# A change to a kernel

A Trainium2 kernel in raw Bass. Each change is traced through the code before it is run; then its result is given, and at the end why.

## The inputs

From the reference program:

~~~python
D_MODEL = 1024
BATCH = 1
SEQ = 512
DEPTH = 1
CHUNK = 64
BAND_PREV = 8
BAND = (BAND_PREV + 1) * CHUNK
REL_CLIP = 256
N_REL = REL_CLIP + CHUNK
W_A = D_MODEL // 2
HEAD_A = 64
H_A = W_A // HEAD_A
W_B = D_MODEL // 2
HEAD_B = 64
H_B = W_B // HEAD_B
DECAY_LORA = 64
A_LORA = 64
GATE_LORA = 128
D_FF = 4 * D_MODEL
ATT_COLS = 3 * W_A
RWKV_COLS = 3 * W_B + DECAY_LORA + A_LORA + GATE_LORA
GATE_COLS = 2 * D_MODEL
IN_COLS = ATT_COLS + RWKV_COLS + GATE_COLS
RMS_EPS = 1e-6
GN_EPS = HEAD_B * 1e-5
NEG_INF = -1e30
DEPTH_2 = 2
N_EVEN = (DEPTH_2 + 1) // 2
N_ODD = DEPTH_2 // 2
MIX_WIDTH = D_MODEL
HALF = MIX_WIDTH // 2
ML_HEADS = 4
ML_HD = HALF // ML_HEADS
ML_CHUNK = 64
FOX_HEADS = 8
FOX_HD = HALF // FOX_HEADS
FOX_QBLOCK = 128
SSM_HEADDIM = 64
SSM_HEADS = HALF // SSM_HEADDIM
SSM_GROUPS = 2
SSM_HPG = SSM_HEADS // SSM_GROUPS
SSM_STATE = 128
SSM_CONV = 4
SSM_CHUNK = 128
SSM_CONV_CH = HALF + 2 * SSM_GROUPS * SSM_STATE
POOL_WINDOWS = (2, 4, 8, 16)
FFN_CONV = 3
def setup_inputs(seed=0):
    out = dict(first_inputs(seed))
    for name, value in second_inputs(seed + 1).items():
        if name != "x":
            out[name + "_2"] = value
    return out
def setup_inputs(seed=0):
    import zlib
    import numpy as np
    out = dict(_drawn_inputs(seed))
    spreads = {}
    factors = {'ev_ml_norm_2': 8.0,
     'od_conv_b_2': 8.0,
     'od_d_skip_2': 8.0,
     'od_ssm_norm_2': 8.0,
     'od_pool_b_2': 8.0,
     'od_pool_scale_2': 2.824,
     'ffn_conv_b_2': 6.562}
    for name, (base, spread) in spreads.items():
        noise = np.random.default_rng([zlib.crc32(name.encode()), seed]).standard_normal(out[name].shape)
        drawn = base * np.exp(spread * noise) if base else spread * noise
        out[name] = __import__('jax').numpy.asarray(drawn.astype(out[name].dtype))
    for name, factor in factors.items():
        out[name] = (out[name] * factor).astype(out[name].dtype)
    return out
~~~

## The kernel

This version passes the check below. Parts that the changes do not touch are left out, as marked.

~~~python
from contextlib import ExitStack
import numpy as np
import concourse.bass as bass
from concourse import mybir
F32 = mybir.dt.float32
F32R = mybir.dt.float32r
BF16 = mybir.dt.bfloat16
I32 = mybir.dt.int32
ALU = mybir.AluOpType
ACT = mybir.ActivationFunctionType
AX_X = mybir.AxisListType.X
P = 128
T = 512
NT = T // P
D = 1024
KD = D // P
# ... lines 17 to 19 left out
HD = 64
# ... lines 21 to 27 left out
RMS_EPS = 1e-6
LN_EPS = 1e-5
GN_EPS = HD * 1e-5
# ... lines 31 to 47 left out
    at, out = 0, {}
# ... lines 49 to 52 left out
class Signal:
    def __init__(self, sem):
        self.sem, self.base = sem, 0
    def at(self, n):
        return self.base + n
    def close(self, n):
        self.base += n
class Chain:
    def __init__(self, sem):
        self.sem, self.n = sem, 0
    def link(self, eng, ins):
        self.n += 1
        ins.then_inc(self.sem, 1)
        eng.wait_ge(self.sem, self.n)
class Weights:
    def __init__(self, raw, split, landed, high_done, low_done, unit_used, source, n_units):
        self.raw, self.split, self.landed, self.source, self.n_units = raw, split, landed, source, n_units
        self.high_done, self.low_done, self.unit_used = high_done, low_done, unit_used
        self.block, self.loaded, self.highs, self.lows, self.used = 0, 0, 0, 0, 0
# ... lines 72 to 78 left out
    def free(self, ins, signal=None, n=0):
# ... lines 80 to 112 left out
def network(nc, x_t, vectors, constants, rel_rev, stream, bias_line, out_t, upto=None):
    n_units = stream.shape[0]
    ctx = ExitStack()
    with ctx:
        def sb(name, shape, dt=F32):
            return ctx.enter_context(nc.sbuf_tensor(name, shape, dt))
        def sem(name):
            return ctx.enter_context(nc.semaphore(name))
# ... lines 121 to 138 left out
        ones = sb("ones", [P, T])
        col = sb("col", [P, 128])
# ... lines 141 to 144 left out
        ps = ctx.enter_context(nc.psum_tensor("ps", [P, 8, T], F32))
        def v(name, i=0, n=1, rows=P):
            a = vec_cols[name][0] + i
            return vec[0:rows, a:a + n]
        def c(name, i=0, n=None, rows=P):
            a, m = con_cols[name]
            return con[0:rows, a + i:a + i + (m if n is None else n)]
        ident = c("ident")
        eps_of = {RMS_EPS: c("eps", 0, 1), LN_EPS: c("eps", 1, 1), GN_EPS: c("eps", 2, 1)}
        one = ones[:, 0:1]
        dve_chain = Chain(sem("dve_chain"))
        act_chain = Chain(sem("act_chain"))
        pool_chain = Chain(sem("pool_chain"))
        inputs_landed = sem("inputs_landed")
        wts = Weights(raw_units, split_units, [sem(f"unit_landed_{i}") for i in range(RING)], sem("unit_high"),
                      sem("unit_low"), sem("unit_used"), stream, n_units)
        tile_ready = Signal(sem("tile_ready"))
# ... lines 162 to 167 stand in the diff
        high_out = Signal(sem("high_out"))
        low_out = Signal(sem("low_out"))
        pe_out = Signal(sem("pe_out"))
        pe_out2 = Signal(sem("pe_out2"))
        pe_out3 = Signal(sem("pe_out3"))
        dma_out = Signal(sem("dma_out"))
        V, S, TE, G = nc.vector, nc.scalar, nc.tensor, nc.gpsimd
        def bank(b, a=0, n=T, rows=slice(0, P)):
            return ps[rows, b, a:a + n]
        def tok(k, c0, n=P):
            return slice(c0 * P, c0 * P + n)
        def half(hh):
            return slice(HD * (hh % 2), HD * (hh % 2) + HD)
# ... lines 181 to 194 left out
        def weight_programs(block, act=True):
            @block.sync
            def _(sp):
                wts.load(sp)
            @block.gpsimd
            def _(pool):
                wts.subtract_low(pool, G)
            if act:
                @block.scalar
                def _(a):
                    wts.round_high(a, S)
        def of(t):
            return lambda half, k: t[:, half, k, :]
        def split_tiles(src, dst):
            with nc.Block() as block:
                @block.scalar
                def _(act):
                    for t in range(KD):
                        S.activation(dst[:, 0, t, :], src(t), ACT.Copy).then_inc(high_out.sem, 1)
                @block.vector
                def _(dve):
                    for t in range(0, KD, 2):
                        dve.wait_ge(high_out.sem, high_out.at(t + 1))
                        V.tensor_tensor(dst[:, 1, t, :], src(t), dst[:, 0, t, :].bitcast(F32), ALU.subtract)
                @block.gpsimd
                def _(pool):
                    for t in range(1, KD, 2):
# ... lines 222 to 233 stand in the diff
                return eng.tensor_tensor(split[:, 1, t, :], final(t), split[:, 0, t, :].bitcast(F32), ALU.subtract)
            with nc.Block() as block:
# ... lines 236 to 264 stand in the diff
                        if split is not None:
                            S.activation(split[:, 0, t, :], final(t), ACT.Identity,
                                         bias=0.0 if bias is None else bias(t)).then_inc(high_out.sem, 1)
                        if bias is not None:
                            S.activation(out(t), out(t), ACT.Identity, bias=bias(t)).then_inc(act_out2.sem, 1)
# ... lines 270 to 295 stand in the diff
                            subtract(V, n)
                if add_to is not None or split is not None:
                    @block.gpsimd
                    def _(pool):
                        if add_to is not None:
                            for t in range(1, KD, 2):
                                pool.wait_ge(dve_out2.sem, dve_out2.at(t + 1))
                                G.tensor_tensor(add_to(t), add_to(t), scaled(t), ALU.add).then_inc(pe_out2.sem, 1)
                        if split is not None:
                            for n in range(KD - 3):
# ... lines 306 to 319 stand in the diff
        def xt(t):
            return x[:, t, :]
        def wt(a):
            return lambda t: w[:, a + t, :]
        def to_token_major(jobs, scaled=None):
            n_banks = 4 * len(jobs)
            with nc.Block() as block:
                @block.tensor
                def _(pe):
                    for n in range(n_banks):
                        src = jobs[n // 4][0]
                        if n >= 4:
                            pe.wait_ge(tile_read.sem, tile_read.at(n - 3))
                        for t in range(4):
                            ins = TE.transpose(bank(n % 4, t * P, P), w[:, src + t, tok(0, n % 4)], ident)
                        ins.then_inc(tile_ready.sem, 1)
# ... lines 336 to 352 left out
        def split_rows(dve, rows, n, tile, j, rest, rounded):
            left, part = w[0:n, rest, :], w[0:n, rounded, 0:256].bitcast(BF16)
            src = rows
            for k in range(3):
# ... lines 357 to 361 left out
                src = left
        def one_hot(hd, n):
            return one_head[0:PARTS, hd:hd + 1].to_broadcast([PARTS, n])
        def attention(kind, q0, k0, vt0, out0, tmp, parts=None, f_cols=None, bias0=None):
# ... lines 366 to 373 left out
            sums, negs, lows = (col[:, a:a + n_items] for a in (64, 96, 48))
# ... lines 375 to 383 left out
            with nc.Block() as block:
                @block.tensor
                def _(pe):
# ... lines 387 to 415 left out
                    def values(n):
# ... lines 417 to 522 left out
                def _(act):
                    wts.round_high(act, S)
                @block.gpsimd
                def _(pool):
                    wts.subtract_low(pool, G)
# ... lines 528 to 543 left out
                def _(dve):
                    line = w[0:HEADS, 1:3, :].rearrange("p a t -> p (a t)")
                    V.memset(ones[:, :], 1.0)
                    dve_chain.link(dve, V.memset(line, 0.0))
                    dve.wait_ge(inputs_landed, 64)
                    V.tensor_copy(line[:, REL_CLIP:REL_CLIP + BAND_BIAS], w[0:HEADS, 0, 0:BAND_BIAS])
                    V.tensor_copy(line[:, 0:REL_CLIP],
                                  w[0:HEADS, 0, 0:1].to_broadcast([HEADS, REL_CLIP])).then_inc(dve_out.sem, 1)
# ... lines 552 to 555 left out
                def _(dve):
                    V.tensor_copy(ident_h[:, :], ident)
                    V.tensor_copy(diag_qk_h[:, :], c("diag_qk"))
                    V.tensor_copy(diag_st_h[:, :], c("diag_st"))
                    dve_chain.link(dve, V.memset(one_head[:, :], 0.0))
                    for k in range(3):
                        r = slice(32 * k, 32 * k + HEADS)
                        V.tensor_copy(one_head[r, :], con[r, con_cols["ident"][0] + 32 * k:con_cols["ident"][0] + 32 * k + HEADS])
                    dve_chain.link(dve, V.memset(w[HD:P, 20:28, T - HD:T], NEG))
        YB, YA = 0, 4
        Q1 = 8
        def stage_qkv():
            u0 = wts.block // UNIT
            with nc.Block() as block:
                @block.tensor
                def _(pe):
                    product(pe, 12, KD, of(xs))
                weight_programs(block, act=False)
                @block.scalar
                def _(act):
                    for m in range(12):
                        wts.round_high(act, S, u0 + m + SPLIT)
                        act.wait_ge(tile_ready.sem, tile_ready.at(m + 1))
                        S.activation(w[:, Q1 + m, :], bank(m % 4), ACT.Copy,
                                     scale=HD ** -0.5 if m < 4 else 1.0).then_inc(tile_read.sem, 1)
            tile_ready.close(12)
            tile_read.close(12)
        def stage_rwkv_in():
# ... lines 584 to 587 left out
            with nc.Block() as block:
                @block.tensor
                def _(pe):
                    product(pe, 14, KD, of(xs))
                weight_programs(block, act=False)
                @block.scalar
                def _(act):
                    act.wait_ge(dve_out2.sem, dve_out2.at(1))
                    for m in range(14):
                        wts.round_high(act, S, u0 + m + SPLIT)
                        act.wait_ge(tile_ready.sem, tile_ready.at(m + 1))
                        if m >= 2:
                            act.wait_ge(dve_out.sem, dve_out.at(m - 1))
                        S.activation(pads[m % 2][:, 1:T + 1], bank(m % 4), ACT.Copy).then_inc(tile_read.sem, 1)
                @block.vector
                def _(dve):
                    V.memset(pads[0][:, 0:1], 0.0)
                    V.memset(pads[1][:, 0:1], 0.0).then_inc(dve_out2.sem, 1)
                    dve.wait_ge(dve_out2.sem, dve_out2.at(1))
                    for m in range(14):
# ... lines 608 to 611 left out
                        V.scalar_tensor_tensor(mixed, mixed, v("shift_mu", m), p[:, 1:T + 1], ALU.mult,
                                               ALU.add).then_inc(dve_out.sem, 1)
            tile_ready.close(14)
            tile_read.close(14)
            dve_out.close(14)
            dve_out2.close(1)
# ... lines 618 to 626 stand in the diff
                        act.wait_ge(tile_ready.sem, tile_ready.at(3 * t + 1))
                        S.activation(w[:, LW + t, :], bank(0), ACT.Sigmoid, bias=v("w0", t)).then_inc(tile_read.sem, 1)
                        act.wait_ge(tile_ready.sem, tile_ready.at(3 * t + 2))
# ... lines 630 to 638 stand in the diff
                    for t in range(4):
                        if t >= 1:
                            pe.wait_ge(tile_read.sem, tile_read.at(3 * t - 2))
                        TE.matmul(bank(0), v("w2a2", t * P, P)[0:HD], w[0:HD, CW, :], start=True,
# ... lines 643 to 645 left out
                        TE.matmul(bank(1), v("w2a2", t * P, P)[HD:P], w[HD:P, CW, :], start=True,
                                  stop=True).then_inc(tile_ready.sem, 1)
                        if t >= 1:
                            pe.wait_ge(tile_read.sem, tile_read.at(3 * t))
# ... lines 650 to 669 stand in the diff
                        dve.wait_ge(tile_read.sem, tile_read.at(3 * t + 2))
                        tmp = w[:, BO + t, :]
                        dve_chain.link(dve, V.tensor_scalar(tmp, a, -1.0, v("k_a", t), ALU.add, ALU.mult))
                        dve_chain.link(dve, V.scalar_tensor_tensor(kt, tmp, 1.0, kt, ALU.add, ALU.mult))
                        V.scalar_tensor_tensor(tmp, w[:, R + t, :], v("r_k", t), kt, ALU.mult,
                                               ALU.mult).then_inc(dve_out2.sem, 1)
                        dve_chain.link(dve, V.tensor_scalar(lw, lw, -float(np.exp(-0.5)), None, ALU.mult))
                        for ch in range(NT):
                            s = slice(ch * P, (ch + 1) * P)
                            dve_chain.link(dve, V.tensor_tensor_scan(cm[:, s], ones[:, 0:P], lw[:, s], 0.0,
                                                                     ALU.mult, ALU.add))
# ... lines 681 to 703 stand in the diff
                    for t in range(4):
                        act.wait_ge(dve_out.sem, dve_out.at(t + 1))
                        e = w[:, EE + t, :]
                        S.activation(e, e, ACT.Exp).then_inc(act_out.sem, 1)
                    for t in range(4):
                        act.wait_ge(dve_out2.sem, dve_out2.at(t + 1))
                        e, cm = w[:, EE + t, :], w[:, CM + t, :]
                        S.activation(e, cm, ACT.Exp, scale=-1.0).then_inc(act_out.sem, 1)
                        act_chain.link(act, S.activation(cm, cm, ACT.Exp))
                        S.activation(col[:, 32 + 4 * t:36 + 4 * t], cm[:, P - 1::P], ACT.Copy).then_inc(act_out2.sem, 1)
                    act.wait_ge(dve_out2.sem, dve_out2.at(4))
                    S.activation(col[:, 16:32], col[:, 16:32], ACT.Exp).then_inc(act_out2.sem, 1)
                @block.vector
                def _(dve):
# ... lines 718 to 722 left out
                    for t in range(4):
                        kk = w[:, KK + t, :]
                        dve.wait_ge(act_out.sem, act_out.at(t + 1))
                        dve_chain.link(dve, V.scalar_tensor_tensor(w[:, AT + t, :], kk, -1.0, w[:, EE + t, :],
                                                                   ALU.mult, ALU.mult))
                        V.tensor_tensor(kk, kk, w[:, AA + t, :], ALU.mult).then_inc(dve_out2.sem, 1)
                    dve.wait_ge(dve_out2.sem, dve_out2.at(4))
                    for t in range(4):
                        e = w[:, EE + t, :]
                        dve.wait_ge(act_out.sem, act_out.at(5 + t))
                        V.tensor_tensor(w[:, KK + t, :], w[:, KK + t, :], e, ALU.mult)
                        V.tensor_tensor(w[:, K + t, :], w[:, K + t, :], e, ALU.mult)
                        dve.wait_ge(act_out2.sem, act_out2.at(t + 1))
# ... lines 736 to 743 left out
        def stage_rwkv_chunks():
# ... lines 745 to 777 left out
                def _(dve):
                    V.memset(w[:, N4[0]:N4[0] + 4, :], 0.0)
                    V.memset(w[:, N4[1]:N4[1] + 4, :], 0.0)
                    dve_chain.link(dve, V.memset(z, 0.0))
            with nc.Block() as block:
# ... lines 783 to 870 left out
                def _(dve):
                    def first(g, ch):
# ... lines 873 to 889 left out
                    def add_u(l):
                        def step(g, ch):
# ... lines 892 to 894 left out
                            V.tensor_tensor(w[:, UU[g], :], w[:, UU[g], :], bank(4 * g + 2),
                                            ALU.add).then_inc(dve_s[g].sem, 1)
# ... lines 897 to 914 left out
                def _(act):
# ... lines 916 to 933 left out
                    def output(g, ch):
                        wait_pe(act, g, ch, PE_YZ)
                        S.activation(w[:, YB + 2 * g:YB + 2 * g + 2, cols(ch)],
                                     bank(4 * g + 2, 0, 256).rearrange("p (a t) -> p a t", a=2),
                                     ACT.Copy).then_inc(act_s[g].sem, 1)
                    for ch in range(NT):
                        for step in (token_major, inverse, right_side, taken_up, output):
                            for g in range(2):
                                step(g, ch)
            for g in range(2):
                pe_s[g].close(PE_YZ * NT)
# ... lines 945 to 951 stand in the diff
                def _(dve):
                    for t in range(4):
                        y = w[:, YB + t, :]
                        dve_chain.link(dve, V.tensor_tensor(y, y, w[:, BO + t, :], ALU.add))
                        dve_chain.link(dve, V.tensor_tensor(y, y, w[:, GG + t, :], ALU.mult))
        def stage_merge():
# ... lines 958 to 961 left out
            with nc.Block() as block:
# ... lines 963 to 975 left out
                def _(act):
# ... lines 977 to 979 left out
                    for m in range(KD):
                        for j in range(2):
# ... lines 982 to 986 left out
                            S.activation(w[:, GA + 2 * (m % 2) + j, :], bank(n % 8),
                                         ACT.Sigmoid, bias=v("gate_bias", 8 * j + m)).then_inc(tile_read.sem, 1)
# ... lines 989 to 1011 left out
        def stage_linear(n_k, src, mode, out=None):
            with nc.Block() as block:
                @block.tensor
                def _(pe):
                    product(pe, KD, n_k, src)
# ... lines 1017 to 1036 left out
                def _(pe):
                    product(pe, n_tiles, KD, of(xs))
# ... lines 1039 to 1052 left out
                def _(dve):
                    for m in range(n_tiles):
                        r, q = w[:, RL + m % 2, :], w[:, SQ + m % 2, :]
                        dve.wait_ge(tile_read.sem, tile_read.at(m + 1))
                        V.tensor_tensor(q, r, r, ALU.mult).then_inc(dve_out.sem, 1)
                        dve.wait_ge(high_out.sem, high_out.at(m + 1))
                        dve_chain.link(dve, V.tensor_tensor(hidden1[:, 1, m, :], q,
                                                            hidden1[:, 0, m, :].bitcast(F32), ALU.subtract))
# ... lines 1061 to 1067 left out
        def stage_even_in():
            scale = {0: float(P) ** -0.5, 4: HD ** -0.5}
# ... lines 1070 to 1072 left out
                def _(pe):
                    product(pe, 28, KD, of(xs))
                    for j, (a, n) in enumerate(((0, 4), (4, 4), (8, 8))):
                        for k in range(KD):
                            g = v("ev_gates", 16 * k + a, n)
                            ins = TE.matmul(ps[0:n, 4 + j, :], g, xt(k), start=(k == 0), stop=(k == KD - 1))
                        ins.then_inc(pe_out.sem, 1)
# ... lines 1080 to 1101 left out
                def _(act):
                    wts.round_high(act, S)
                    for j, n in ((1, 4), (2, 8)):
                        tmp = w[0:n, ROWS + j + 3, :]
                        act.wait_ge(dve_out.sem, dve_out.at(j))
                        act_chain.link(act, S.activation(tmp, tmp, ACT.Exp, scale=-1.0))
                        S.activation(tmp, tmp, ACT.Ln, bias=ones[0:n, 0:1]).then_inc(act_out.sem, 1)
# ... lines 1109 to 1115 left out
                def _(pe):
                    for i in range(NT):
                        ins = TE.matmul(bank(0, 4 * i, 4), w[0:4, ROWS + 1, tok(0, i)], c("ident", 0, 4, rows=4),
                                        start=True, stop=True)
                    ins.then_inc(tile_ready.sem, 1)
                @block.vector
                def _(dve):
                    dve.wait_ge(tile_ready.sem, tile_ready.at(1))
                    dve_chain.link(dve, V.tensor_copy(col[:, 16:32], bank(0, 0, 16)))
                    dve_chain.link(dve, V.memset(w[:, ML_PARTS:ML_PARTS + 2, :], 0.0))
                    for n, first, tile in ((4, (ROWS + 1, ROWS), ML_PARTS), (8, (ROWS + 2, ROWS + 3), FORGET_PARTS)):
                        for j in range(2):
                            split_rows(dve, w[0:n, first[j], :], n, tile, j, ROWS + 6, ROWS + 7)
# ... lines 1129 to 1132 left out
                def _(act):
                    for t in range(4):
                        S.activation(w[:, 12 + t, :], w[:, 12 + t, :], ACT.Sigmoid).then_inc(act_out.sem, 1)
                @block.vector
                def _(dve):
                    for t in range(4):
                        dve.wait_ge(act_out.sem, act_out.at(t + 1))
                        V.tensor_tensor(w[:, HM + t, :], w[:, HM + t, :], w[:, 12 + t, :], ALU.mult)
            act_out.close(4)
        def stage_conv_ffn_up(layer):
            y0 = 2 * FF2
            u0 = wts.block // UNIT
            with nc.Block() as block:
                @block.tensor
                def _(pe):
                    product(pe, 2 * FF2, KD, of(xs))
# ... lines 1149 to 1153 left out
                def _(act):
                    def gate(j):
                        act.wait_ge(tile_read.sem, tile_read.at(2 * j + 2))
                        S.activation(w[:, y0 + 4 + j % 2, :], w[:, y0 + (2 * j + 1) % 4, :], ACT.Sigmoid
                                     ).then_inc(act_out2.sem, 1)
                        act.wait_ge(dve_out.sem, dve_out.at(j + 1))
                        S.activation(hidden2[:, 0, j, :], w[:, y0 + 2 * j % 4, :], ACT.Copy).then_inc(high_out.sem, 1)
                    for m in range(2 * FF2):
                        wts.round_high(act, S, u0 + m + SPLIT)
                        act.wait_ge(tile_ready.sem, tile_ready.at(m + 1))
                        if m >= 4:
                            act.wait_ge(dve_out2.sem, dve_out2.at((m - 4) // 2 + 1))
                        S.activation(w[:, y0 + m % 4, :], bank(m % 4), ACT.Identity, scale=taps(m)[2],
                                     bias=v("ffn_b", layer * 44 + (m % 2) * FF2 + m // 2)).then_inc(act_out.sem, 1)
# ... lines 1168 to 1171 left out
                def _(dve):
                    def conv(m):
                        y, b = w[:, y0 + m % 4, :], bank(m % 4)
                        dve.wait_ge(act_out.sem, act_out.at(m + 1))
                        dve_chain.link(dve, V.scalar_tensor_tensor(y[:, 1:T], b[:, 0:T - 1], taps(m)[1], y[:, 1:T],
                                                                   ALU.mult, ALU.add))
                        V.scalar_tensor_tensor(y[:, 2:T], b[:, 0:T - 2], taps(m)[0], y[:, 2:T], ALU.mult,
                                               ALU.add).then_inc(tile_read.sem, 1)
                    def join(j):
                        act_gate = w[:, y0 + 4 + j % 2, :]
                        value = w[:, y0 + 2 * j % 4, :]
                        dve.wait_ge(act_out2.sem, act_out2.at(j + 1))
# ... lines 1184 to 1186 left out
                        V.tensor_tensor(hidden2[:, 1, j, :], value, hidden2[:, 0, j, :].bitcast(F32),
                                        ALU.subtract).then_inc(dve_out2.sem, 1)
# ... lines 1189 to 1195 left out
            act_out.close(2 * FF2)
            act_out2.close(FF2)
            dve_out.close(FF2)
# ... lines 1199 to 1205 stand in the diff
        XTK, YS, PO = 16, 20, 24
        def stage_odd_in():
            y0 = 46
            u0 = wts.block // UNIT
            with nc.Block() as block:
                @block.tensor
                def _(pe):
                    product(pe, 16, KD, of(xs))
                    for k in range(KD):
                        ins = TE.matmul(ps[0:8, 4, :], v("od_dt", 8 * k, 8), xt(k), start=(k == 0), stop=(k == KD - 1))
                    ins.then_inc(pe_out.sem, 1)
                weight_programs(block, act=False)
                @block.scalar
                def _(act):
                    for m in range(16):
# ... lines 1221 to 1224 left out
                        S.activation(w[:, m, :], bank(m % 4), ACT.Identity, scale=v("conv_w", 24 + m - 4),
                                     bias=v("conv_b", m - 4)).then_inc(act_out.sem, 1)
                        act.wait_ge(tile_read.sem, tile_read.at(m + 1))
                        S.activation(w[:, y0 + m % 2, :], w[:, m, :], ACT.Sigmoid).then_inc(act_out2.sem, 1)
                    wts.round_high(act, S)
                @block.vector
                def _(dve):
                    for m in range(16):
                        y, b = w[:, m, :], bank(m % 4)
                        dve.wait_ge(tile_ready.sem, tile_ready.at(m + 1))
                        if 4 <= m < 12:
                            dve.wait_ge(act_out.sem, act_out.at(m - 3))
# ... lines 1237 to 1242 left out
                            dve.wait_ge(act_out2.sem, act_out2.at(m - 3))
# ... lines 1244 to 1251 left out
            with nc.Block() as block:
                @block.vector
                def _(dve):
                    dve.wait_ge(pe_out.sem, pe_out.at(1))
# ... lines 1256 to 1265 left out
                def _(act):
                    act_chain.link(act, S.activation(col[0:8, 8:9], v("a_log", rows=8), ACT.Exp))
                    act.wait_ge(dve_out.sem, dve_out.at(1))
                    act_chain.link(act, S.activation(tmp, tmp, ACT.Exp, scale=-1.0))
                    S.activation(tmp, tmp, ACT.Ln, bias=ones[0:8, 0:1]).then_inc(act_out.sem, 1)
# ... lines 1271 to 1275 left out
                def _(pe):
                    for i in range(NT):
                        ins = TE.matmul(bank(0, 8 * i, 8), w[0:8, ROWS2, tok(0, i)], c("ident", 0, 8, rows=8),
                                        start=True, stop=True)
                    ins.then_inc(tile_ready.sem, 1)
                @block.vector
                def _(dve):
                    dve.wait_ge(tile_ready.sem, tile_ready.at(1))
                    dve_chain.link(dve, V.tensor_copy(col[:, 16:48], bank(0, 0, 32)))
                    dve_chain.link(dve, V.memset(w[:, SSD_PARTS, :], 0.0))
                    for j in range(2):
                        split_rows(dve, w[0:8, ROWS2 + 2 + j, :], 8, SSD_PARTS, j, ROWS2 + 5, ROWS2 + 1)
            tile_ready.close(1)
        def stage_ssd():
# ... lines 1290 to 1293 left out
            with nc.Block() as block:
                @block.tensor
                def _(pe):
# ... lines 1297 to 1312 left out
                    def values(n):
# ... lines 1314 to 1325 left out
                def _(act):
                    for n, (g, j, hh) in enumerate(items):
                        wd = T - j * P
                        act.wait_ge(tile_ready.sem, tile_ready.at(n + 1))
                        if n >= 2:
                            act.wait_ge(dve_out.sem, dve_out.at(n - 1))
                        S.activation(e[n % 2][:, 0:wd], bank(2 + n % 2, 0, wd), ACT.Exp).then_inc(act_out.sem, 1)
                    for t in range(4):
                        S.activation(w[:, 32 + t, :], w[:, ZG + t, :], ACT.Sigmoid).then_inc(act_out2.sem, 1)
                @block.vector
                def _(dve):
                    for n, (g, j, hh) in enumerate(items):
                        wd = T - j * P
                        dve.wait_ge(act_out.sem, act_out.at(n + 1))
                        if n >= 2:
                            dve.wait_ge(pe_out.sem, pe_out.at(n - 1))
                        V.tensor_tensor(m_[n % 2][:, 0:wd], bank((n // 4) % 2, 0, wd), e[n % 2][:, 0:wd],
                                        ALU.mult).then_inc(dve_out.sem, 1)
                    dve.wait_ge(pe_out.sem, pe_out.at(n_items))
                    for t in range(4):
# ... lines 1346 to 1348 left out
                        dve.wait_ge(act_out2.sem, act_out2.at(t + 1))
# ... lines 1350 to 1356 left out
        def stage_pool():
            with nc.Block() as block:
                @block.vector
                def _(dve):
                    for g, win in enumerate(WINDOWS):
                        u = w[:, PL + g, :]
                        a, b = w[:, PO + g, :], w[:, 28 + g, :]
                        src, s = u, 1
                        while s < win:
# ... lines 1366 to 1368 left out
                            src, s = dst, 2 * s
# ... lines 1370 to 1372 left out
                        V.tensor_tensor(a, src, u, ALU.subtract).then_inc(dve_out.sem, 1)
# ... lines 1374 to 1379 left out
                def _(pe):
                    for g in range(4):
                        pe.wait_ge(dve_out.sem, dve_out.at(g + 1))
                        TE.matmul(bank(g), v("pool_w", g * P, P), w[:, PO + g, :], start=True,
                                  stop=True).then_inc(tile_ready.sem, 1)
            dve_out.close(4)
            tile_ready.close(4)
        def stage_store():
            with nc.Block() as block:
                @block.sync
                def _(sp):
# ... lines 1391 to 1397 stand in the diff
            ("norm1", lambda: norm(xt, tiles8, D, RMS_EPS, lambda t: v("pre_mix_g", t), wt(40), all_d, sq0=30,
                                   split=xs)),
            ("qkv", stage_qkv),
# ... lines 1401 to 1406 left out
            ("mix_split", lambda: split_tiles(wt(0), mix_split)),
            ("merge", stage_merge),
            ("w_out", lambda: stage_linear(KD, of(merged_split), "copy", wt(0))),
            ("post_mix", lambda: norm(wt(0), tiles8, D, RMS_EPS, lambda t: v("post_mix_g", t), None, all_d,
                                      add_to=xt, sq0=8)),
            ("pre_ffn", lambda: norm(xt, tiles8, D, RMS_EPS, lambda t: v("pre_ffn_g", t), wt(20), all_d, sq0=8,
                                     split=xs)),
            ("up_a", stage_relu2_up),
            ("down_a", lambda: stage_linear(FF1 // 2, of(hidden1), "copy", wt(36))),
            ("up_b", stage_relu2_up),
            ("down_b", lambda: stage_linear(FF1 // 2, of(hidden1), "add", wt(36))),
            ("post_ffn", lambda: norm(wt(36), tiles8, D, RMS_EPS, lambda t: v("post_ffn_g", t), None, all_d,
                                      add_to=xt, sq0=0, split=xs)),
            ("even_in", stage_even_in),
            ("ml_tok", lambda: to_token_major([(8, 36), (24, 40)])),
# ... lines 1422 to 1428 stand in the diff
            ("even_out", lambda: stage_linear(KD, of(even_split), "residual")),
            ("ln1_0", lambda: layer_norm("ln1", 0, xs)),
            ("ffn_up_0", lambda: stage_conv_ffn_up(0)),
# ... lines 1432 to 1434 left out
            ("x_tok", lambda: to_token_major([(XS, XTK)], scaled=lambda i: col[:, 16 + 8 * i:24 + 8 * i])),
            ("ssd", stage_ssd),
            ("ssm_norm", lambda: norm(wt(YS), [[0, 1, 2, 3]], HALF, LN_EPS, lambda t: v("ssm_norm", t), wt(YS),
                                      all_d, sq0=28)),
            ("pool", stage_pool),
            ("odd_split", lambda: split_tiles(wt(YS), odd_split)),
# ... lines 1441 to 1478 left out
        at, k = cols[name]
# ... lines 1480 to 1518 left out
        at, k = cols[name]
# ... lines 1520 to 1556 left out
~~~

## The check

Each version is built for the chip and then run in the instruction-level simulator with its race detector on. The run must end, and the outputs must be finite and agree with the reference within bounds. A version can fail by a data race, a semaphore race, a deadlock, NaN or inf, wrong values, a read of memory that it has not written, or a refusal by the build. The simulator fills memory that was never written with NaN and refuses most reads of bytes that still belong to an earlier tile.

## Change 1, to the kernel above

~~~diff
--- before.py
+++ after.py
@@ -162,6 +162,7 @@
         tile_read = Signal(sem("tile_read"))
         act_out = Signal(sem("act_out"))
         act_out2 = Signal(sem("act_out2"))
+        act_out3 = Signal(sem("act_out3"))
         dve_out = Signal(sem("dve_out"))
         dve_out2 = Signal(sem("dve_out2"))
         dve_out3 = Signal(sem("dve_out3"))
@@ -222,12 +223,30 @@
                         pool.wait_ge(high_out.sem, high_out.at(t + 1))
                         G.tensor_tensor(dst[:, 1, t, :], src(t), dst[:, 0, t, :].bitcast(F32), ALU.subtract)
             high_out.close(KD)
-        def norm(src, groups, mean_of, eps, gain, out, sums, centre=False, bias=None, add_to=None, sq0=0,
-                 factor0=None, split=None):
+        def token_sums(b, n_cols, member, tile, group, first):
+            for i in range(NT):
+                at = (group * NT + i) * n_cols
+                ins = TE.matmul(bank(b, at, n_cols), tile[:, i * P:(i + 1) * P], member, start=first and i == 0,
+                                stop=True, skip_group_check=True)
+            return ins
+        def spread(b, values, n_cols, group):
+            for i in range(NT):
+                for m in range(n_cols):
+                    at = (group * NT + i) * n_cols + m
+                    n = P // n_cols
+                    ins = TE.matmul(bank(b, i * P, P, slice(m * n, (m + 1) * n)),
+                                    values[:, at:at + 1].to_broadcast([P, n]), ident, start=True, stop=True)
+            return ins
+        all_features = ones[:, 0:1]
+        by_head = c("same_head")[:, 0::HD]
+        def norm(src, groups, mean_of, eps, gain, out, member, centre=False, bias=None, add_to=None, sq0=0,
+                 split=None):
             n_g = len(groups)
             order = [(g, t) for g, ts in enumerate(groups) for t in ts]
             size = len(groups[0])
-            factor0 = sq0 + 8 if factor0 is None else factor0
+            nm = member.shape[-1]
+            n_stat = n_g * NT * nm
+            means, factors = col[:, 0:n_stat], col[:, 32:32 + n_stat]
             scaled = wt(sq0) if add_to is not None else out
             final = add_to if add_to is not None else out
             def subtract(eng, t):
@@ -236,29 +255,31 @@
                 @block.tensor
                 def _(pe):
                     if centre:
-                        for g, ts in enumerate(groups):
-                            for i, t in enumerate(ts):
-                                ins = TE.matmul(bank(g % 4), sums, src(t), start=(i == 0), stop=(i == size - 1))
-                            ins.then_inc(pe_out.sem, 1)
-                    for g, ts in enumerate(groups):
-                        for i, t in enumerate(ts):
-                            pe.wait_ge(act_out.sem, act_out.at(g * size + i + 1))
-                            ins = TE.matmul(bank(4 + g % 4), sums, w[:, sq0 + g * size + i, :],
-                                            start=(i == 0), stop=(i == size - 1))
-                        ins.then_inc(tile_ready.sem, 1)
+                        for n, (g, t) in enumerate(order):
+                            ins = token_sums(4, nm, member, src(t), g, n == 0)
+                        ins.then_inc(pe_out.sem, 1)
+                        pe.wait_ge(dve_out3.sem, dve_out3.at(1))
+                        for g in range(n_g):
+                            spread(g, means, nm, g).then_inc(pe_out.sem, 1)
+                    for n, (g, t) in enumerate(order):
+                        pe.wait_ge(act_out.sem, act_out.at(n + 1))
+                        ins = token_sums(0, nm, member, w[:, sq0 + n, :], g, n == 0)
+                    ins.then_inc(tile_ready.sem, 1)
+                    pe.wait_ge(dve_out3.sem, dve_out3.at(centre + 1))
+                    for g in range(n_g):
+                        spread(4 + g, factors, nm, g).then_inc(tile_ready.sem, 1)
                 @block.scalar
                 def _(act):
                     for n, (g, t) in enumerate(order):
                         if centre:
                             act.wait_ge(dve_out.sem, dve_out.at(n + 1))
                         S.activation(w[:, sq0 + n, :], src(t), ACT.Square).then_inc(act_out.sem, 1)
-                    for g in range(n_g):
-                        act.wait_ge(tile_ready.sem, tile_ready.at(g + 1))
-                        S.activation(w[:, factor0 + g, :], bank(4 + g % 4), ACT.Sqrt, scale=1.0 / mean_of,
-                                     bias=eps_of[eps]).then_inc(act_out2.sem, 1)
+                    act.wait_ge(tile_ready.sem, tile_ready.at(1))
+                    S.activation(factors, bank(0, 0, n_stat), ACT.Sqrt, scale=1.0 / mean_of,
+                                 bias=eps_of[eps]).then_inc(act_out2.sem, 1)
                     for n, (g, t) in enumerate(order):
                         if add_to is not None and split is not None:
-                            sig = (dve_out3, pe_out2)[t % 2]
+                            sig = (low_out, pe_out2)[t % 2]
                             act.wait_ge(sig.sem, sig.at(t // 2 + 1))
                         elif bias is not None or split is not None:
                             act.wait_ge(dve_out2.sem, dve_out2.at(n + 1))
@@ -270,26 +291,30 @@
                 def wait_halves(eng, n):
                     eng.wait_ge(high_out.sem, high_out.at(n + 1))
                     if bias is not None:
-                        eng.wait_ge(act_out2.sem, act_out2.at(n_g + n + 1))
+                        eng.wait_ge(act_out2.sem, act_out2.at(n + 2))
                 @block.vector
                 def _(dve):
                     if centre:
+                        dve.wait_ge(pe_out.sem, pe_out.at(1))
+                        V.tensor_scalar(means, bank(4, 0, n_stat), 1.0 / mean_of, None,
+                                        ALU.mult).then_inc(dve_out3.sem, 1)
                         for g, ts in enumerate(groups):
-                            dve.wait_ge(pe_out.sem, pe_out.at(g + 1))
+                            dve.wait_ge(pe_out.sem, pe_out.at(g + 2))
                             for t in ts:
-                                V.scalar_tensor_tensor(src(t), bank(g % 4), -1.0 / mean_of, src(t), ALU.mult,
+                                V.scalar_tensor_tensor(src(t), bank(g), -1.0, src(t), ALU.mult,
                                                        ALU.add).then_inc(dve_out.sem, 1)
                         dve.wait_ge(dve_out.sem, dve_out.at(len(order)))
+                    dve.wait_ge(act_out2.sem, act_out2.at(1))
+                    V.reciprocal(factors, factors).then_inc(dve_out3.sem, 1)
                     for g, ts in enumerate(groups):
-                        dve.wait_ge(act_out2.sem, act_out2.at(g + 1))
-                        r = w[:, factor0 + g, :]
-                        dve_chain.link(dve, V.reciprocal(r, r))
+                        dve.wait_ge(tile_ready.sem, tile_ready.at(g + 2))
+                        r = bank(4 + g)
                         for n, t in enumerate(ts):
                             V.scalar_tensor_tensor(scaled(t), src(t), gain(t), r, ALU.mult,
                                                    ALU.mult).then_inc(dve_out2.sem, 1)
                             if add_to is not None and t % 2 == 0:
                                 dve.wait_ge(dve_out2.sem, dve_out2.at(t + 1))
-                                V.tensor_tensor(add_to(t), add_to(t), scaled(t), ALU.add).then_inc(dve_out3.sem, 1)
+                                V.tensor_tensor(add_to(t), add_to(t), scaled(t), ALU.add).then_inc(low_out.sem, 1)
                     if split is not None:
                         for n in range(KD - 3, KD):
                             wait_halves(dve, n)
@@ -306,14 +331,15 @@
                                 wait_halves(pool, n)
                                 subtract(G, n)
             if centre:
-                pe_out.close(n_g)
+                pe_out.close(n_g + 1)
                 dve_out.close(len(order))
             act_out.close(len(order))
-            tile_ready.close(n_g)
-            act_out2.close(n_g + (len(order) if bias is not None else 0))
+            tile_ready.close(n_g + 1)
+            dve_out3.close(centre + 1)
+            act_out2.close(1 + (len(order) if bias is not None else 0))
             dve_out2.close(len(order))
             if add_to is not None:
-                dve_out3.close(KD // 2)
+                low_out.close(KD // 2)
                 pe_out2.close(KD // 2)
             if split is not None:
                 high_out.close(KD)
@@ -618,9 +644,13 @@
         R, K, VV, CW, CG = 0, 8, 12, 16, 17
         LW, CM, AA, KK, GG, EE, AT, BO = 18, 22, 26, 30, 34, 38, 42, 46
         def stage_rwkv_prepare():
-            with nc.Block() as block:
-                @block.scalar
-                def _(act):
+            key_norms = col[:, 64:96]
+            with nc.Block() as block:
+                @block.scalar
+                def _(act):
+                    for t in range(4):
+                        act.wait_ge(dve_out.sem, dve_out.at(t + 1))
+                        S.activation(w[:, AT + t, :], w[:, KK + t, :], ACT.Square).then_inc(act_out3.sem, 1)
                     act_chain.link(act, S.activation(w[0:HD, CW, :], w[0:HD, CW, :], ACT.Tanh))
                     S.activation(w[:, CG, :], w[:, CG, :], ACT.Sigmoid).then_inc(act_out.sem, 1)
                     for t in range(4):
@@ -630,9 +660,8 @@
                         S.activation(w[:, AA + t, :], bank(1), ACT.Sigmoid, bias=v("a0", t)).then_inc(tile_read.sem, 1)
                         act.wait_ge(tile_ready.sem, tile_ready.at(3 * t + 3))
                         S.activation(w[:, GG + t, :], bank(2), ACT.Copy).then_inc(tile_read.sem, 1)
-                    for t in range(4):
-                        act.wait_ge(pe_out.sem, pe_out.at(t + 1))
-                        S.activation(w[:, EE + t, :], bank(4 + t), ACT.Sqrt).then_inc(act_out2.sem, 1)
+                    act.wait_ge(pe_out.sem, pe_out.at(1))
+                    S.activation(key_norms, bank(3, 0, 32), ACT.Sqrt).then_inc(act_out2.sem, 1)
                 @block.tensor
                 def _(pe):
                     pe.wait_ge(act_out.sem, act_out.at(1))
@@ -650,20 +679,29 @@
                         TE.matmul(bank(2), v("g2", t * P, P), w[:, CG, :], start=True,
                                   stop=True).then_inc(tile_ready.sem, 1)
                     for t in range(4):
-                        pe.wait_ge(dve_out.sem, dve_out.at(t + 1))
-                        TE.matmul(bank(4 + t), c("same_head"), w[:, AT + t, :], start=True,
-                                  stop=True).then_inc(pe_out.sem, 1)
-                    for t in range(4):
-                        pe.wait_ge(act_out2.sem, act_out2.at(t + 1))
+                        pe.wait_ge(act_out3.sem, act_out3.at(t + 1))
+                        ins = token_sums(3, 2, by_head, w[:, AT + t, :], t, t == 0)
+                    ins.then_inc(pe_out.sem, 1)
+                    pe.wait_ge(dve_out.sem, dve_out.at(5))
+                    for t in range(4):
+                        spread(4 + t, key_norms, 2, t).then_inc(pe_out.sem, 1)
+                    for t in range(4):
+                        pe.wait_ge(dve_out3.sem, dve_out3.at(t + 1))
                         pe.wait_ge(dve_out2.sem, dve_out2.at(t + 1))
                         TE.matmul(bank(4 + t), c("same_head"), w[:, BO + t, :], start=True,
                                   stop=True).then_inc(pe_out.sem, 1)
                 @block.vector
                 def _(dve):
                     for t in range(4):
-                        kk, sq = w[:, KK + t, :], w[:, AT + t, :]
-                        dve_chain.link(dve, V.tensor_scalar(kk, w[:, K + t, :], v("k_k", t), None, ALU.mult))
-                        V.tensor_tensor(sq, kk, kk, ALU.mult).then_inc(dve_out.sem, 1)
+                        V.tensor_scalar(w[:, KK + t, :], w[:, K + t, :], v("k_k", t), None,
+                                        ALU.mult).then_inc(dve_out.sem, 1)
+                    dve.wait_ge(act_out2.sem, act_out2.at(1))
+                    dve_chain.link(dve, V.tensor_scalar(key_norms, key_norms, 1e-12, None, ALU.max))
+                    V.reciprocal(key_norms, key_norms).then_inc(dve_out.sem, 1)
+                    for t in range(4):
+                        kk = w[:, KK + t, :]
+                        dve.wait_ge(pe_out.sem, pe_out.at(t + 2))
+                        V.tensor_tensor(kk, kk, bank(4 + t), ALU.mult).then_inc(dve_out3.sem, 1)
                     for t in range(4):
                         kt, lw, a = w[:, K + t, :], w[:, LW + t, :], w[:, AA + t, :]
                         cm = w[:, CM + t, :]
@@ -681,23 +719,18 @@
                             mid = col[:, 0:1]
                             dve_chain.link(dve, V.tensor_copy(mid, cm[:, ch * P + HD - 1:ch * P + HD]))
                             dve_chain.link(dve, V.tensor_scalar(cm[:, s], cm[:, s], mid, None, ALU.subtract))
-                    dve.wait_ge(dve_out2.sem, dve_out2.at(4))
-                    for t in range(4):
-                        kk, rn = w[:, KK + t, :], w[:, EE + t, :]
-                        dve.wait_ge(act_out2.sem, act_out2.at(t + 1))
-                        dve_chain.link(dve, V.tensor_scalar(rn, rn, 1e-12, None, ALU.max))
-                        dve_chain.link(dve, V.reciprocal(rn, rn))
-                        dve_chain.link(dve, V.tensor_tensor(kk, kk, rn, ALU.mult))
-                    for t in range(4):
-                        dve.wait_ge(pe_out.sem, pe_out.at(5 + t))
+                    for t in range(4):
+                        dve.wait_ge(pe_out.sem, pe_out.at(6 + t))
                         dve_chain.link(dve, V.tensor_tensor(w[:, BO + t, :], bank(4 + t), w[:, VV + t, :], ALU.mult))
             tile_ready.close(12)
             tile_read.close(12)
-            pe_out.close(8)
+            pe_out.close(9)
             act_out.close(1)
-            act_out2.close(4)
-            dve_out.close(4)
+            act_out2.close(1)
+            act_out3.close(4)
+            dve_out.close(5)
             dve_out2.close(4)
+            dve_out3.close(4)
             with nc.Block() as block:
                 @block.scalar
                 def _(act):
@@ -945,7 +978,7 @@
                 dve_s[g].close(DVE_Z * NT)
                 act_s[g].close(ACT_Y * NT)
         def stage_rwkv_out():
-            norm(wt(YB), [[0], [1], [2], [3]], HD, GN_EPS, lambda t: v("ln_x_w", t), wt(YB), c("same_head"),
+            norm(wt(YB), [[0], [1], [2], [3]], HD, GN_EPS, lambda t: v("ln_x_w", t), wt(YB), by_head,
                  centre=True, bias=lambda t: v("ln_x_b", t), sq0=18)
             with nc.Block() as block:
                 @block.vector
@@ -1199,7 +1232,7 @@
             high_out.close(FF2)
             dve_out2.close(FF2)
         def layer_norm(name, layer, split=None):
-            norm(xt, [list(range(KD))], D, LN_EPS, lambda t: v(name + "_g", KD * layer + t), xt, ones[:, 0:P],
+            norm(xt, [list(range(KD))], D, LN_EPS, lambda t: v(name + "_g", KD * layer + t), xt, all_features,
                  centre=True, bias=lambda t: v(name + "_b", KD * layer + t), sq0=0, split=split)
         ZG, XS, BM, CMM, PL = 0, 4, 8, 10, 12
         ROWS2, SSD_PARTS = 40, 44
@@ -1391,7 +1424,7 @@
                     sp.dma_start(out_t.rearrange("(k p) t -> p k t", p=P), x[:, :, :]).then_inc(dma_out.sem, 16)
                     sp.wait_ge(dma_out.sem, dma_out.at(16))
             dma_out.close(16)
-        all_d = ones[:, 0:P]
+        all_d = all_features
         tiles8 = [list(range(KD))]
         steps = [
             ("inputs", stage_inputs),
@@ -1422,7 +1455,7 @@
             ("mlstm", lambda: attention("mlstm", 0, 4, 36, HM, 44, parts=ML_PARTS,
                                         f_cols=lambda i, hd: col[:, 16 + 4 * i + hd:17 + 4 * i + hd])),
             ("ml_norm", lambda: norm(wt(HM), [[0], [1], [2], [3]], P, LN_EPS, lambda t: v("ml_norm", t), wt(HM),
-                                     all_d, centre=True, sq0=4, factor0=8)),
+                                     all_d, centre=True, sq0=4)),
             ("ml_gate", stage_ml_gate),
             ("forget", lambda: attention("forget", 16, 20, 40, HF2, 44, parts=FORGET_PARTS)),
             ("even_split", lambda: split_tiles(lambda t: w[:, t if t < 4 else HF2 + t - 4, :], even_split)),
~~~

### Trace

1. The hunks in order.
   - Signals: adds `act_out3`.
   - Before `norm`: adds `token_sums`, `spread`, `all_features` (a [P,1] column of ones) and `by_head` ([P,2], columns 0 and 64 of `same_head`).
   - `norm`: statistics become token-major. Sums of x go to bank 4, means to `col[:, 0:n_stat]`, and spread means to banks g. Sums of squares go to bank 0, factors to `col[:, 32:32+n_stat]`, and spread factors to banks 4+g.
   - `norm` signals: `pe_out` reaches n_g+1, `tile_ready` n_g+1, `dve_out3` centre+1, and `act_out2` 1 plus the bias count. `low_out` replaces `dve_out3` for the residual adds.
   - `stage_rwkv_prepare`: ACT makes the squares (`act_out3`). Sums go to bank 3, norms to `col[:, 64:96]`, spreads to banks 4 to 7, and the closes change.
   - Callers: `rwkv_out` passes `by_head`, `layer_norm` and `all_d` pass one column, and `ml_norm` loses `factor0`.

2. `token_sums` shapes. `TE.matmul(bank(b, at, n_cols), tile[:, i * P:(i + 1) * P], member, ...)` has a stationary [128 features, 128 tokens] and a moving [128, nm], so the output is [128 tokens, nm]. With n_g=4 and nm=2, `at` runs 0, 2, ... 30, which is 32 columns. With one group and nm=1 it runs 0 to 3. The start flag is `first and i == 0`, a single clear of the bank's bits. By the Trainium skill's PSUM page, the later columns find clear bits and overwrite, and later tiles of the same group accumulate. The columns are disjoint, so one start suffices.

3. `spread` shapes. The stationary is `values[:, at:at+1].to_broadcast([P, n])` and the moving operand is `ident`, so output row r, column t equals values[t]. For nm=2, n=64, and the rows are 0:64 and 64:128. For nm=1 all 128 rows are written. Each matmul has start=True and nothing accumulates afterwards, so clearing bits does no harm. Token tile i lands in columns i·128 onward, matching the feature-major layout.

4. Do the `col` ranges hit live data? In `rwkv_out`, means take 0:32 and factors 32:64, after the chunk stage has used 16:48. In `ml_norm`, means take 0:16 and factors 32:48, after "mlstm" read `col[:, 16 + 4 * i ...]`. `ssm_norm` comes after `x_tok` and `ssd`, so 16:48 is no longer needed by the printed steps. Attention's columns (48, 64, 96) belong to that stage as far as printed. Some readers of `col` are left out; no printed one conflicts.

5. `norm` without centring (norm1, one group of 8). PE waits `act_out` 1..8, sums to bank 0 and increments `tile_ready` to 1. ACT waits for 1, reads bank 0 columns 0:4 into `factors`, and sets `act_out2` to 1. DVE takes the reciprocal and sets `dve_out3` to 1. PE waits `dve_out3.at(0 + 1)`, spreads to bank 4 and sets `tile_ready` to 2. DVE waits `tile_ready.at(2)`. There is no cycle, and the closes are 8, 2, 1 and 1, which match.

6. The residual signal. `sig = (low_out, pe_out2)[t % 2]` waits `t // 2 + 1`. DVE increments `low_out` for t = 0, 2, 4, 6, which is 4, and `low_out.close(KD // 2)` is also 4. The printed `norm` lines have no other `low_out` increment.

7. `norm` with centring and four groups of one tile (`rwkv_out`). PE sums to bank 4, `pe_out` = 1. DVE makes the means, `dve_out3` = 1. PE spreads to banks 0..3, `pe_out` = 2..5. DVE at g=0 waits 2, reads bank 0 once, `dve_out` = 1. ACT squares tile 0, `act_out` = 1, and PE then writes bank 0. DVE has finished its only read of bank 0 by then and is on bank 1. This case closes through the group size of one.

8. Does the same hold for `layer_norm`, whose only group is `list(range(KD))`? DVE waits `pe_out.at(2)` and then runs `for t in ts: V.scalar_tensor_tensor(src(t), bank(g), -1.0, src(t), ...)` with g=0. So all eight instructions read the full 512 columns of bank 0, taking `dve_out` from 1 to 8.
   - ACT at n=0 waits `dve_out.at(1)`, squares and sets `act_out` = 1.
   - PE at n=0 waits only `act_out.at(0 + 1)` and issues `token_sums(0, nm, member, w[:, sq0 + 0, :], 0, True)`, writing bank 0 columns 0..3 on all 128 partitions.
   - At that moment DVE still has t=1..7 to read from bank 0. A middle trip, n=3, needs `act_out` 4, so only DVE reads 0..3 are done while t=4..7 remain. At the last trip, n=7, everything is done, but seven earlier writes were not ordered.

9. Does another wait hold PE back? Before this loop PE passed `dve_out3.at(1)`, which fires when the means are written, before any subtraction. DVE's `dve.wait_ge(dve_out.sem, dve_out.at(len(order)))` comes after the reads and holds only DVE. No PE wait on `dve_out` exists. The removed code summed squares into `bank(4 + g % 4)`, away from the mean bank. So PE writes and DVE reads of the same words are unordered. The PSUM page also names TensorE writing and VectorE reading the same bank and quadrant as a collision. In value terms, tokens 0..3 would subtract partial sums of squares instead of their means.

10. `stage_rwkv_prepare`. ACT waits `dve_out` 1..4 first, and DVE gives those without waiting. PE's sums wait `act_out3` 1..4, then `pe_out` = 1. ACT takes the square root of bank 3 columns 0:32, `act_out2` = 1. DVE clamps and inverts, `dve_out` = 5. PE spreads to banks 4..7, `pe_out` = 2..5. DVE multiplies, `dve_out3` 1..4. PE overwrites bank 4+t only after `dve_out3.at(t + 1)`, `pe_out` = 6..9. The closes of 9, 1, 4, 5, 4 and 4 match. The unlinked write of KK is ordered by `act_out2`, which follows ACT's reads.

11. Operand legality. The DVE subtraction and scaling each take one PSUM tensor; ACT reads PSUM and writes SBUF. Nothing printed calls for a refusal by the build.

12. Weighing. Earlier steps (norm1, RWKV, post_mix, `rwkv_out`, `ml_norm`) close. At `ln1_0` the square sums enter bank 0 while DVE still reads the spread mean from it, and no wait orders them. The race detector should report this before any output is compared; wrong values would be the consequence behind it. The forecast is a data race on PSUM bank 0.

Verdict before the run: it fails with a data race (chance of passing: 4 in 100).

### Result

The version failed with a data race.

~~~text
PsumBankConflict: PSUM bank conflict (core 0): PE WRITE(ps) and the earlier DVE READ(ps) both use PSUM bank 0, partitions 0-31, and nothing orders them: the earlier instruction is DVE instruction #910 and engine PE is only synchronized with DVE instructions through #903.
Prior Instruction I-11705 : DVE TensorScalarPtr out=[dt.float32@x_set+3584:[[4096, 128], [1, 512]]] in=[dt.float32@ps_set:[[4096, 128], [1, 512]], -1, dt.float32@x_set+3584:[[4096, 128], [1, 512]]] op0=AluOpType.mult reverse0=False op1=AluOpType.add reverse1=False apply_transpose=False is_tensor_scalar_addr=False is_scalar_tensor_tensor=True is_tensor_tensor_scan=False negate_second_output=False  update:S[dve_out]++1
Current Instruction I-11605 :  PE Matmult wait:S[act_out]>=156 out=[dt.float32@ps_set:[[4096, 128], [1, 1]]] in=[dt.float32@ones_set:[[512, 128], [1, 1]], dt.float32@work_set:[[25600, 128], [1, 128]]] start_tensor_calc=True stop_tensor_calc=True tile_size=(128, 128) tile_position=(0, 0) 
~~~

## Trying a fix

Steps 8 and 9 found it: DVE #910 is the t=7 subtraction (`x_set+3584`), while `S[act_out]>=156` orders PE only through #903, t=0. Square sums need a bank whose readers PE already awaits; bank 4 qualifies through `dve_out3.at(1)`, without delaying PE.

~~~diff
--- before.py
+++ after.py
@@ -264,5 +264,5 @@
                     for n, (g, t) in enumerate(order):
                         pe.wait_ge(act_out.sem, act_out.at(n + 1))
-                        ins = token_sums(0, nm, member, w[:, sq0 + n, :], g, n == 0)
+                        ins = token_sums(4, nm, member, w[:, sq0 + n, :], g, n == 0)
                     ins.then_inc(tile_ready.sem, 1)
                     pe.wait_ge(dve_out3.sem, dve_out3.at(centre + 1))
@@ -276,5 +276,5 @@
                         S.activation(w[:, sq0 + n, :], src(t), ACT.Square).then_inc(act_out.sem, 1)
                     act.wait_ge(tile_ready.sem, tile_ready.at(1))
-                    S.activation(factors, bank(0, 0, n_stat), ACT.Sqrt, scale=1.0 / mean_of,
+                    S.activation(factors, bank(4, 0, n_stat), ACT.Sqrt, scale=1.0 / mean_of,
                                  bias=eps_of[eps]).then_inc(act_out2.sem, 1)
                     for n, (g, t) in enumerate(order):
~~~

The only DVE read of the x sums in bank 4 precedes `dve_out3.at(1)`, which PE awaits. The factor spread reuses bank 4 only after ACT's read, through `act_out2` and `dve_out3`. The start flag clears the old sums' bits, and no semaphore count changes. The risk left is a later fault the stop hid, in the convolution FFN or odd layer, or accuracy at the end; the printed orderings there close, so a pass is likely. Chance of passing: 90 in 100.

The patched version passed the check.

The pass confirms that both edited lines together remove the unordered write, in the simulator; the patched version was not run on a chip. It cures the fault: the square sums enter a bank whose earlier reader PE already awaits. No wait is added, so no overlap is given up, and the token-major statistics stay. Keeping bank 0 behind a PE wait for all the subtractions would also order it, but would hold back the sums.

## Why change 1 failed

A semaphore wait orders only what precedes the increments that it counts, so waiting for one square leaves the later subtractions uncovered. The Trainium skill's PSUM page asks for guarding by bank and quadrant. Before the change the mean stayed in `bank(g % 4)` and the square sums in `bank(4 + g % 4)`.

A chip is exposed too: the same page gives `PSUM_COLLISION` when this pair accesses one bank and quadrant at once, and columns 0 to 3 of the mean could be overwritten before DVE has read them (not run).

The trace in hindsight. Step 8 decided it by counting the reads of the bank against the PE wait, and step 9 closed the escape by showing that no other PE wait covers the remaining reads. The message confirms the count. Step 7 holds for its case, because groups of one tile leave no further read of bank 0. Steps 5, 6 and 10 recount correctly against the printed closes, and the pass of the patched version, which leaves those counts alone, supports them in the simulator. Step 4 rested in part on readers of `col` in left-out lines, and said so.

To carry over. When a change moves a result into a PSUM bank that another engine reads in a loop, count every read of that bank against the wait ahead of the new write, for the caller with the longest group as well as for groups of one tile.
